# Row-tiled TensorE matmuls over bank pairs in the weight fold and the down projection, with a semaphore hand-over of PSUM banks between row tiles

A Trainium2 kernel in Tile, reviewed for correctness before it was run.

## The reference

~~~python
import jax, jax.numpy as jnp
from jax import lax
import numpy as np
D_MODEL = 1024
BATCH = 1
SEQ = 2048
DEPTH = 1
N_MIXERS = 2
POOL_EXPAND = 2
D_POOL = POOL_EXPAND * D_MODEL
POOL_WINDOWS = (2, 4, 8, 16)
N_POOL_GROUPS = len(POOL_WINDOWS)
POOL_GROUP = D_POOL // N_POOL_GROUPS
HEAD_DIM = 64
N_HEADS = D_MODEL // HEAD_DIM
N_KV = 4
HPG = N_HEADS // N_KV
D_ATT = N_HEADS * HEAD_DIM
D_KV = N_KV * HEAD_DIM
N_BRANCH = 3
CMP_BLOCK = 32
CMP_STRIDE = 16
CMP_HIDDEN = 4 * HEAD_DIM
SEL_BLOCK = 64
SEL_TOPN = 8
WINDOW = 256
Q_BLOCK = 64
NSA_SPLITS = (D_ATT, D_KV, D_KV, D_KV, D_KV, D_KV, D_KV, D_ATT, N_BRANCH * N_HEADS)
NSA_VALUE_SLOTS = (2, 4, 6)
D_NSA_IN = sum(NSA_SPLITS)
N_POOL_LAYERS = (DEPTH + N_MIXERS - 1) // N_MIXERS
N_NSA_LAYERS = DEPTH // N_MIXERS
DN_ALPHA = (2.0 * DEPTH) ** 0.25
DN_BETA = (8.0 * DEPTH) ** -0.25
LN_EPS = 1e-5
NEG_INF = -1e30
FORCE_SCORE = 1e9
kernel_name = 'hybrid_pool_nsa_deepnorm'
def layer_norm(x, g, b):
    xf = x.astype(jnp.float32)
    mu = jnp.mean(xf, axis=-1, keepdims=True)
    var = jnp.mean(jnp.square(xf - mu), axis=-1, keepdims=True)
    y = (xf - mu) * lax.rsqrt(var + LN_EPS) * g.astype(jnp.float32) + b.astype(jnp.float32)
    return y.astype(x.dtype)
def alibi_slopes():
    h = jnp.arange(1, N_HEADS + 1, dtype=jnp.float32)
    return (2.0 ** (-8.0 * h / N_HEADS)).reshape(N_KV, HPG)
def masked_softmax(s, valid):
    p = jax.nn.softmax(jnp.where(valid, s, NEG_INF), axis=-1)
    return jnp.where(valid, p, 0.0)
def pool_mixer(x, w_in, w_grp, scale, w_out):
    B, S, _ = x.shape
    h = x @ w_in
    u, z = h[..., :D_POOL], h[..., D_POOL:]
    u = u.astype(jnp.float32).reshape(B, S, N_POOL_GROUPS, POOL_GROUP)
    csum = jnp.cumsum(u, axis=1)
    t = jnp.arange(S)
    outs = []
    for g, w in enumerate(POOL_WINDOWS):
        c = csum[:, :, g]
        lag = jnp.pad(c, ((0, 0), (w, 0), (0, 0)))[:, :S]
        cnt = jnp.minimum(t + 1, w).astype(jnp.float32)[None, :, None]
        outs.append((c - lag) / cnt - u[:, :, g])
    m = jnp.stack(outs, axis=2).astype(x.dtype)
    m = jnp.einsum('bsgc,gcd->bsgd', m, w_grp).reshape(B, S, D_POOL) * scale
    return (m * jax.nn.silu(z)) @ w_out
def nsa_mixer(x, w_in, pos_k, w1_k, w2_k, pos_v, w1_v, w2_v, w_out):
    B, S, _ = x.shape
    dt = x.dtype
    h = x @ w_in
    q, kc, vc, ks, vs, kw, vw, z, gl = jnp.split(h, np.cumsum(NSA_SPLITS)[:-1].tolist(), axis=-1)
    q = q.reshape(B, S, N_KV, HPG, HEAD_DIM) * (HEAD_DIM ** -0.5)
    kc, vc, ks, vs, kw, vw = [a.reshape(B, S, N_KV, HEAD_DIM) for a in (kc, vc, ks, vs, kw, vw)]
    gates = jax.nn.sigmoid(gl.astype(jnp.float32)).reshape(B, S, N_KV, HPG, N_BRANCH)
    slopes = alibi_slopes()[None, :, :, None, None]
    n_cmp = (S - CMP_BLOCK) // CMP_STRIDE + 1
    cmp_idx = np.arange(n_cmp)[:, None] * CMP_STRIDE + np.arange(CMP_BLOCK)[None, :]
    cmp_end = jnp.asarray(cmp_idx[:, -1], dtype=jnp.int32)
    def compress(a, pos, w1, w2):
        blk = a[:, cmp_idx] + pos[None, None, :, None, :]
        blk = blk.transpose(0, 1, 3, 2, 4).reshape(B, n_cmp, N_KV, CMP_BLOCK * HEAD_DIM)
        return jax.nn.silu(blk @ w1) @ w2
    k_cmp = compress(kc, pos_k, w1_k, w2_k)
    v_cmp = compress(vc, pos_v, w1_v, w2_v)
    n_sel = S // SEL_BLOCK
    top_n = min(SEL_TOPN, n_sel)
    c0 = np.arange(n_cmp)[:, None] * CMP_STRIDE
    j0 = np.arange(n_sel)[None, :] * SEL_BLOCK
    overlap = jnp.asarray((c0 < j0 + SEL_BLOCK) & (c0 + CMP_BLOCK > j0), dtype=jnp.float32)
    ks_blk = ks.reshape(B, n_sel, SEL_BLOCK, N_KV, HEAD_DIM).transpose(0, 3, 1, 2, 4)
    vs_blk = vs.reshape(B, n_sel, SEL_BLOCK, N_KV, HEAD_DIM).transpose(0, 3, 1, 2, 4)
    b_ix = jnp.arange(B)[:, None, None, None]
    g_ix = jnp.arange(N_KV)[None, :, None, None]
    blk_ids = jnp.arange(n_sel)
    in_blk = jnp.arange(SEL_BLOCK)
    kw_pad = jnp.pad(kw, ((0, 0), (WINDOW, 0), (0, 0), (0, 0)))
    vw_pad = jnp.pad(vw, ((0, 0), (WINDOW, 0), (0, 0), (0, 0)))
    win_off = jnp.arange(WINDOW + Q_BLOCK) - WINDOW
    def block(i):
        q0 = i * Q_BLOCK
        qb = lax.dynamic_slice_in_dim(q, q0, Q_BLOCK, axis=1)
        gb = lax.dynamic_slice_in_dim(gates, q0, Q_BLOCK, axis=1)
        t = q0 + jnp.arange(Q_BLOCK)
        dist = t[:, None] - cmp_end[None, :]
        s = jnp.einsum('bqghd,bcgd->bghqc', qb, k_cmp).astype(jnp.float32)
        s = s - slopes * dist.astype(jnp.float32)
        p_cmp = masked_softmax(s, dist >= 0)
        o_cmp = jnp.einsum('bghqc,bcgd->bqghd', p_cmp.astype(dt), v_cmp)
        imp = jnp.einsum('bghqc,cn->bgqn', p_cmp, overlap)
        cur = t // SEL_BLOCK
        forced = (blk_ids[None] == 0) | (blk_ids[None] == cur[:, None]) | (blk_ids[None] == cur[:, None] - 1)
        future = blk_ids[None] > cur[:, None]
        imp = jnp.where(forced, FORCE_SCORE, jnp.where(future, NEG_INF, imp))
        _, sel = lax.top_k(imp, top_n)
        k_g = ks_blk[b_ix, g_ix, sel].reshape(B, N_KV, Q_BLOCK, top_n * SEL_BLOCK, HEAD_DIM)
        v_g = vs_blk[b_ix, g_ix, sel].reshape(B, N_KV, Q_BLOCK, top_n * SEL_BLOCK, HEAD_DIM)
        pos = (sel[..., None] * SEL_BLOCK + in_blk).reshape(B, N_KV, Q_BLOCK, top_n * SEL_BLOCK)
        dist = t[None, None, :, None] - pos
        s = jnp.einsum('bqghd,bgqkd->bghqk', qb, k_g).astype(jnp.float32)
        s = s - slopes * dist[:, :, None].astype(jnp.float32)
        p = masked_softmax(s, (dist >= 0)[:, :, None])
        o_sel = jnp.einsum('bghqk,bgqkd->bqghd', p.astype(dt), v_g)
        kwb = lax.dynamic_slice_in_dim(kw_pad, q0, WINDOW + Q_BLOCK, axis=1)
        vwb = lax.dynamic_slice_in_dim(vw_pad, q0, WINDOW + Q_BLOCK, axis=1)
        spos = q0 + win_off
        dist = t[:, None] - spos[None, :]
        valid = (dist >= 0) & (dist < WINDOW) & (spos[None, :] >= 0)
        s = jnp.einsum('bqghd,bkgd->bghqk', qb, kwb).astype(jnp.float32)
        s = s - slopes * dist.astype(jnp.float32)
        p = masked_softmax(s, valid)
        o_win = jnp.einsum('bghqk,bkgd->bqghd', p.astype(dt), vwb)
        o = gb[..., 0:1] * o_cmp + gb[..., 1:2] * o_sel + gb[..., 2:3] * o_win
        return o.astype(dt).reshape(B, Q_BLOCK, D_ATT)
    o = lax.map(block, jnp.arange(S // Q_BLOCK))
    o = o.transpose(1, 0, 2, 3).reshape(B, S, D_ATT)
    return (o * jax.nn.silu(z)) @ w_out
def setup_inputs(seed: int = 0) -> dict:
    key = jax.random.key(seed)
    k = jax.random.split(key, 16)
    nA, nB = N_POOL_LAYERS, N_NSA_LAYERS
    def nrm(kk, shape, scale):
        return jax.random.normal(kk, shape, jnp.float32) * scale
    pool_col = jnp.asarray(np.concatenate([np.full(D_POOL, DN_BETA), np.ones(D_POOL)]), dtype=jnp.float32)
    nsa_col = jnp.asarray(np.concatenate([np.full(n, DN_BETA if s in NSA_VALUE_SLOTS else 1.0)
                                          for s, n in enumerate(NSA_SPLITS)]), dtype=jnp.float32)
    return {
        'x': nrm(k[0], (BATCH, SEQ, D_MODEL), 1.0),
        'ln_g': 1.0 + nrm(k[1], (DEPTH, D_MODEL), 0.02),
        'ln_b': nrm(k[2], (DEPTH, D_MODEL), 0.02),
        'pool_w_in': nrm(k[3], (nA, D_MODEL, 2 * D_POOL), D_MODEL ** -0.5) * pool_col,
        'pool_w_grp': nrm(k[4], (nA, N_POOL_GROUPS, POOL_GROUP, POOL_GROUP), POOL_GROUP ** -0.5),
        'pool_scale': 1.0 + nrm(k[5], (nA, D_POOL), 0.02),
        'pool_w_out': nrm(k[6], (nA, D_POOL, D_MODEL), D_POOL ** -0.5 * DN_BETA),
        'nsa_w_in': nrm(k[7], (nB, D_MODEL, D_NSA_IN), D_MODEL ** -0.5) * nsa_col,
        'nsa_cmp_pos_k': nrm(k[8], (nB, CMP_BLOCK, HEAD_DIM), 0.02),
        'nsa_cmp_w1_k': nrm(k[9], (nB, CMP_BLOCK * HEAD_DIM, CMP_HIDDEN), (CMP_BLOCK * HEAD_DIM) ** -0.5),
        'nsa_cmp_w2_k': nrm(k[10], (nB, CMP_HIDDEN, HEAD_DIM), CMP_HIDDEN ** -0.5),
        'nsa_cmp_pos_v': nrm(k[11], (nB, CMP_BLOCK, HEAD_DIM), 0.02),
        'nsa_cmp_w1_v': nrm(k[12], (nB, CMP_BLOCK * HEAD_DIM, CMP_HIDDEN), (CMP_BLOCK * HEAD_DIM) ** -0.5),
        'nsa_cmp_w2_v': nrm(k[13], (nB, CMP_HIDDEN, HEAD_DIM), CMP_HIDDEN ** -0.5),
        'nsa_w_out': nrm(k[14], (nB, D_ATT, D_MODEL), D_ATT ** -0.5 * DN_BETA),
    }
def reference(x, ln_g, ln_b, pool_w_in, pool_w_grp, pool_scale, pool_w_out,
              nsa_w_in, nsa_cmp_pos_k, nsa_cmp_w1_k, nsa_cmp_w2_k,
              nsa_cmp_pos_v, nsa_cmp_w1_v, nsa_cmp_w2_v, nsa_w_out):
    for i in range(DEPTH):
        j = i // N_MIXERS
        if i % N_MIXERS == 0:
            y = pool_mixer(x, pool_w_in[j], pool_w_grp[j], pool_scale[j], pool_w_out[j])
        else:
            y = nsa_mixer(x, nsa_w_in[j], nsa_cmp_pos_k[j], nsa_cmp_w1_k[j], nsa_cmp_w2_k[j],
                          nsa_cmp_pos_v[j], nsa_cmp_w1_v[j], nsa_cmp_w2_v[j], nsa_w_out[j])
        x = layer_norm(DN_ALPHA * x + y, ln_g[i], ln_b[i])
    return x
_drawn_inputs = setup_inputs
def setup_inputs(seed=0):
    import zlib
    import numpy as np
    out = dict(_drawn_inputs(seed))
    spreads = {}
    factors = {'ln_b': 2.781, 'pool_scale': 8.0}
    for name, (base, spread) in spreads.items():
        noise = np.random.default_rng([zlib.crc32(name.encode()), seed]).standard_normal(out[name].shape)
        drawn = base * np.exp(spread * noise) if base else spread * noise
        out[name] = __import__('jax').numpy.asarray(drawn.astype(out[name].dtype))
    for name, factor in factors.items():
        out[name] = (out[name] * factor).astype(out[name].dtype)
    return out
~~~

## The kernel before

This version passed the check below.

~~~python
from contextlib import ExitStack
import concourse.bass as bass
import concourse.tile as tile
from concourse import mybir
from concourse._compat import with_exitstack
F32 = mybir.dt.float32
F32R = mybir.dt.float32r
AF = mybir.ActivationFunctionType
OP = mybir.AluOpType
P = 128
S = 2048
D = 1024
DP = 2048
NG = 4
GC = DP // NG
WINDOWS = (2, 4, 8, 16)
ALPHA = 2.0 ** 0.25
EPS = 1e-5
HS = S // 2
KD = D // P
KC = GC // P
NT = DP // P
NP = NT // 2
B = 512
Q = B // 2
OFF = 16
WARM = 19
ORDER = (4, 5, 6, 7, 2, 3, 0, 1)
RIGHT = ((0, "v"), (1, "v"), (4, "z"), (4, "v"), (5, "z"), (5, "v"), (6, "z"), (6, "v"))
W2 = 5
RAW = 6
SCRATCH = 1024
A_SLOT = (0, 1, 6, 2, 3, 4, 5)
class Cell:
    def __init__(self, buf=None):
        self.buf, self.w, self.r = buf, [], []
class Buf:
    def __init__(self, ring, index):
        self.ring, self.index, self.cells, self.users, self.tile = ring, index, {}, [], None
    def __getitem__(self, key):
        if key not in self.cells:
            self.cells[key] = Cell(self)
        return self.cells[key]
class Ring:
    def __init__(self, plan, n, make):
        self.plan, self.n, self.make, self.bufs, self.made = plan, n, make, [], 0
    def take(self, make=None):
        b = Buf(self, len(self.bufs))
        b.make = make or self.make
        b.gate = Op(None, 0, None)
        b.gate.before = [o.gate for o in self.bufs[-1:]]
        if b.index >= self.n:
            b.gate.before += self.bufs[b.index - self.n].users
        b.gate.n = len(self.plan.ops)
        self.plan.ops.append(b.gate)
        self.bufs.append(b)
        return b
class Op:
    def __init__(self, eng, cost, run, size=0):
        self.eng, self.cost, self.run, self.size = eng, cost, run, size
        self.deps, self.succ, self.bufs, self.start, self.before = set(), [], [], None, []
DVE_FIX, DVE_COL = 0.155, 1.04e-3
ACT_FIX, ACT_COL = 0.21, 0.84e-3
MM3 = 0.68
ISSUE = 0.42
RATE = 0.33
LANDING = 2.0
AHEAD = 3.0
SEEN = {"PE": 0.35, "ACT": 0.15, "DVE": 0.15, "POOL": 0.25}
WAIT = 0.15
class Plan:
    def __init__(self):
        self.ops = []
    def add(self, eng, cost, run, R=(), W=(), size=0):
        op = Op(eng, cost, run, size)
        deps = set()
        for c in R:
            deps.update(c.w)
        for c in W:
            deps.update(c.w)
            deps.update(c.r)
        for c in (*R, *W):
            b = c.buf
            if b is not None and b not in op.bufs:
                op.bufs.append(b)
                op.before.append(b.gate)
                if b.index >= b.ring.n:
                    deps.update(b.ring.bufs[b.index - b.ring.n].users)
        for c in R:
            c.r.append(op)
        for c in W:
            c.w, c.r = [op], []
        for b in op.bufs:
            b.users.append(op)
        deps.discard(op)
        op.deps = {d for d in deps if not (d.eng == "PE" and eng == "PE")}
        op.n = len(self.ops)
        self.ops.append(op)
        return op
    def record(self):
        t = 12.0
        for o in self.ops:
            for d in o.deps:
                d.succ.append(o)
            o.then = []
            if o.eng == "PE":
                o.due = t
                t += o.cost
        for o in self.ops:
            for d in o.before:
                d.then.append(o)
            o.then += o.succ
        for o in reversed(self.ops):
            late = min((s.due for s in o.then), default=t + 10 + 1e-3 * o.n)
            if o.eng is None:
                o.due = late
                continue
            gone = LANDING + o.size / RATE / 1e3 if o.size else SEEN[o.eng if isinstance(o.eng, str) else "DVE"]
            late -= o.cost + gone
            o.due = min(o.due, late) if o.eng == "PE" else late
        self.ops = [o for o in self.ops if o.eng is not None]
        engines = ("PE", "ACT", "DVE", "POOL", "SP")
        free = {e: 0.0 for e in engines}
        ready = {e: [] for e in engines}
        pe = [o for o in self.ops if o.eng == "PE"]
        at, bus, done = 0, 0.0, 0
        left = {o: len(o.deps) for o in self.ops}
        est = {o: 0.0 for o in self.ops}
        gone = set()
        for o in self.ops:
            if not o.deps and o.eng != "PE":
                for e in ((o.eng,) if isinstance(o.eng, str) else o.eng):
                    ready[e].append(o)
        def takes(o):
            for b in o.bufs:
                if b.tile is None:
                    for i in range(b.ring.made, b.index + 1):
                        if i >= b.ring.n and any(u.start is None for u in b.ring.bufs[i - b.ring.n].users):
                            return False
            return True
        while done < len(self.ops):
            best = None
            for e in engines:
                if e == "PE":
                    can = [pe[at]] if at < len(pe) and left[pe[at]] == 0 else []
                else:
                    can = ready[e]
                can = [o for o in can if takes(o)]
                if not can:
                    continue
                first = min(max(free[e], est[o], bus - AHEAD if o.size else 0.0) for o in can)
                o = min((o for o in can if est[o] <= first + WAIT), key=lambda o: (o.due, o.n))
                start = max(free[e], est[o])
                if o.size:
                    start = max(start, bus - AHEAD)
                if best is None or start < best[0]:
                    best = (start, e, o)
            assert best is not None, "nothing can run"
            start, e, o = best
            if e == "PE":
                at += 1
            else:
                for r in ((o.eng,) if isinstance(o.eng, str) else o.eng):
                    ready[r].remove(o)
            for b in o.bufs:
                while b.tile is None:
                    r = b.ring
                    r.bufs[r.made].tile = r.bufs[r.made].make()
                    r.made += 1
            if isinstance(o.eng, str):
                o.run()
            else:
                o.run(e)
            free[e] = end = start + o.cost
            o.start = start
            if o.size:
                bus = max(bus, end) + o.size / RATE / 1e3
                end = bus + LANDING
            else:
                end += SEEN[e]
            done += 1
            for s in o.succ:
                est[s] = max(est[s], end)
                left[s] -= 1
                if left[s] == 0 and s.eng != "PE":
                    for r in ((s.eng,) if isinstance(s.eng, str) else s.eng):
                        ready[r].append(s)
        return max(free.values())
@with_exitstack
def pool_mixer_kernel(ctx: ExitStack, tc, x, xT, wuT, wz, wg, scale, wo, ln_g, ln_b, out):
    nc = tc.nc
    plan = Plan()
    const = ctx.enter_context(tc.tile_pool(name="const", bufs=1))
    xp = ctx.enter_context(tc.tile_pool(name="xp", bufs=KD // 2))
    wp = ctx.enter_context(tc.tile_pool(name="wp", bufs=W2))
    rp = ctx.enter_context(tc.tile_pool(name="rp", bufs=RAW))
    zp = ctx.enter_context(tc.tile_pool(name="zp", bufs=2))
    vp = ctx.enter_context(tc.tile_pool(name="vp", bufs=1))
    np_ = ctx.enter_context(tc.tile_pool(name="np", bufs=2))
    sm = ctx.enter_context(tc.tile_pool(name="sm", bufs=4))
    ps = ctx.enter_context(tc.tile_pool(name="ps", bufs=8, space=bass.MemoryType.PSUM))
    dr = ctx.enter_context(tc.tile_pool(name="dr", bufs=1, space=bass.MemoryType.DRAM))
    halo = const.tile([P, NT, OFF], F32, name="halo")
    sc = const.tile([P, NT], F32, name="sc")
    inv = const.tile([P, OFF], F32, name="inv")
    mhalf = const.tile([P, 1], F32, name="mhalf")
    gain = const.tile([P, D], F32, name="gain")
    shift = const.tile([P, D], F32, name="shift")
    wv_d = [dr.tile([P, 2, KD, P], F32, name=f"wv{p}") for p in range(NP)]
    g_d = [[dr.tile([P, 7, B], F32, name=f"g{h}_{p}") for p in range(NP)] for h in range(2)]
    wt_d = [dr.tile([P, 4, B], F32, name=f"wt{k}") for k in range(NP)]
    banks = Ring(plan, 8, lambda: ps.tile([P, B], F32, name="acc"))
    raws = Ring(plan, RAW, lambda: rp.tile([P, 2, B], F32, name="raw"))
    w2s = Ring(plan, W2, lambda: wp.tile([P, 2, 2, B], F32R, name="w2"))
    zr = Ring(plan, 2, lambda: zp.tile([P, 2, HS], F32, name="z"))
    vr = Ring(plan, 1, lambda: vp.tile([P, 2, OFF + HS], F32, name="v"))
    nr = Ring(plan, 2, lambda: np_.tile([P, OFF + HS], F32, name="n"))
    xhs = Ring(plan, KD // 2, lambda: xp.tile([P, 7, B], F32R, name="xh"))
    xls = Ring(plan, KD // 2, lambda: xp.tile([P, 7, B], F32R, name="xl"))
    mvs = Ring(plan, 4, lambda: sm.tile([P, 2], F32, name="mv"))
    rstds = Ring(plan, 4, lambda: sm.tile([P, 1], F32, name="rstd"))
    statss = Ring(plan, 8, lambda: sm.tile([P, 2, 6], F32, name="stats", bufs=8))
    cells = {}
    def cell(*key):
        return cells.setdefault(key, Cell())
    def f32(ap):
        return ap.bitcast(F32)
    def dve(cols, run, R, W):
        return plan.add("DVE", DVE_FIX + DVE_COL * cols, run, R, W)
    def act(cols, run, R, W):
        return plan.add("ACT", ACT_FIX + ACT_COL * cols, run, R, W)
    def dma(kb, run, R, W):
        return plan.add("SP", ISSUE, run, R, W, size=kb)
    def split(cols, hi, lo, src, R, H, L):
        act(cols, lambda: nc.scalar.activation(hi(), src(), AF.Copy), R, H)
        dve(cols, lambda: nc.vector.tensor_sub(lo(), src(), f32(hi())), [*R, *H], L)
    def mm3(o, a, b, first, last, R, W):
        def run():
            (ah, al), (bh, bl), acc = a(), b(), o()
            nc.tensor.matmul(acc, ah, bh, start=first, stop=False, skip_group_check=True)
            nc.tensor.matmul(acc, ah, bl, start=False, stop=False, skip_group_check=True)
            nc.tensor.matmul(acc, al, bh, start=False, stop=last, skip_group_check=True)
        plan.add("PE", MM3, run, R, W)
    def sums(t, a11, a21, a12, a22, cols, C, T):
        dve(cols, lambda: nc.vector.scalar_tensor_tensor(t()[:, 0], a21(), -1.0, a22(), op0=OP.mult, op1=OP.subtract),
            [C[1], C[3]], [T[0]])
        dve(cols, lambda: nc.vector.scalar_tensor_tensor(t()[:, 1], t()[:, 0], -1.0, a11(),
                                                         op0=OP.mult, op1=OP.subtract), [T[0], C[0]], [T[1]])
        dve(cols, lambda: nc.vector.tensor_sub(t()[:, 2], a11(), a21()), [C[0], C[1]], [T[2]])
        dve(cols, lambda: nc.vector.tensor_sub(t()[:, 3], a12(), t()[:, 1]), [C[2], T[1]], [T[3]])
    accs, wgs = {}, {}
    def fold(g, c):
        if c == 0:
            accs[g] = [banks.take() for _ in range(KD)]
        acc = accs[g]
        if c % 2 == 0:
            rg, tg = raws.take(), w2s.take()
            wgs[g] = tg
            r0 = c * P
            fine = g == 0 and c == 0
            for i in range(2):
                dma(256, lambda i=i: nc.sync.dma_start(rg.tile[:, i], wg[g, r0 + i * P:r0 + (i + 1) * P, :]),
                    [], [rg[i]])
                if fine:
                    split(B, lambda i=i: tg.tile[:, 0, i], lambda i=i: tg.tile[:, 1, i], lambda i=i: rg.tile[:, i],
                          [rg[i]], [tg["h", i]], [tg["l", i]])
                if i == 0 and fine:
                    ru, tu = load_u(g, c)
            if not fine:
                split(2 * B, lambda: tg.tile[:, 0], lambda: tg.tile[:, 1], lambda: rg.tile, [rg[0], rg[1]],
                      [tg["h", 0], tg["h", 1]], [tg["l", 0], tg["l", 1]])
                ru, tu = load_u(g, c)
        else:
            ru, tu = load_u(g, c)
        tg, i = wgs[g], c % 2
        for m in range(KD):
            b = m // 4
            cols = slice((m % 4) * P, (m % 4 + 1) * P)
            mm3(lambda m=m: acc[m].tile,
                lambda b=b, cols=cols: (tu.tile[:, 0, b, cols], tu.tile[:, 1, b, cols]),
                lambda: (tg.tile[:, 0, i], tg.tile[:, 1, i]), c == 0, c == KC - 1,
                [tu["h", b], tu["l", b], tg["h", i], tg["l", i]], [acc[m]["d"]])
        if c < KC - 1:
            return
        for half in range(2):
            if g == NG - 1 and half == 1:
                e = vr.take(lambda: vp.tile([P, 2, 2, 4, P], F32, name="v"))
            else:
                e = zr.take(lambda: zp.tile([P, 2, 2, 4, P], F32, name="z"))
            for k in range(4):
                def ev(eng, k=k, e=e, half=half):
                    o = e.tile[:, :, :, k, :]
                    a = acc[half * 4 + k].tile.rearrange("p (q c i) -> p q c i", q=2, c=2)
                    if eng == "ACT":
                        nc.scalar.activation(o, a, AF.Copy)
                    else:
                        nc.vector.tensor_copy(o, a)
                plan.add(("ACT", "DVE"), 0.65, ev, [acc[half * 4 + k]["d"]], [e[k]])
            for q in range(2):
                p = 2 * g + q
                dma(512, lambda q=q, p=p, e=e, half=half: nc.sync.dma_start(wv_d[p][:, :, half * 4:half * 4 + 4, :],
                                                                            e.tile[:, q]),
                    [e[k] for k in range(4)], [cell("wv", p, half)])
    def load_u(g, c):
        ru, tu = raws.take(), w2s.take()
        r = g * GC + c * P
        fine = g == 0 and c == 0
        for b in range(2):
            dma(256, lambda b=b: nc.sync.dma_start(ru.tile[:, b], wuT[r:r + P, b * B:(b + 1) * B]), [], [ru[b]])
            if fine:
                split(B, lambda b=b: tu.tile[:, 0, b], lambda b=b: tu.tile[:, 1, b], lambda b=b: ru.tile[:, b],
                      [ru[b]], [tu["h", b]], [tu["l", b]])
        if not fine:
            split(2 * B, lambda: tu.tile[:, 0], lambda: tu.tile[:, 1], lambda: ru.tile, [ru[0], ru[1]],
                  [tu["h", 0], tu["h", 1]], [tu["l", 0], tu["l", 1]])
        return ru, tu
    xh, xl = {}, {}
    GROUP = (0, 1, 1, 3, 3, 3, 3)
    def x_job(h, k, half):
        ra, rs = nr.take(), nr.take()
        if half == 0:
            xh[h, k], xl[h, k] = xhs.take(), xls.take()
        H, L = xh[h, k], xl[h, k]
        cols = slice(half * Q, (half + 1) * Q)
        def blocks(b):
            return b.tile[:, :4 * Q].rearrange("p (a b) -> p a b", a=4)
        for a in range(2):
            kk = k + a * KD // 2
            src = xT[kk * P:(kk + 1) * P, h * HS:(h + 1) * HS].rearrange("p (a b) -> p a b", a=2)[:, :, cols]
            dma(256, lambda a=a, src=src: nc.sync.dma_start(blocks(ra)[:, 2 * a:2 * a + 2], src), [], [ra[a]])
        C = [ra[0], ra[0], ra[1], ra[1]]
        sums(lambda: blocks(rs), *[lambda i=i: blocks(ra)[:, i] for i in range(4)], Q, C, [rs[i] for i in range(4)])
        for to, frm, n, R in ((0, 0, 1, [ra[0]]), (1, 2, 2, [ra[1]]), (3, 0, 4, [rs[i] for i in range(4)])):
            src = rs if to == 3 else ra
            split(n * Q, lambda to=to, n=n: H.tile[:, to:to + n, cols], lambda to=to, n=n: L.tile[:, to:to + n, cols],
                  lambda src=src, frm=frm, n=n: blocks(src)[:, frm:frm + n], R, [H[to, half]], [L[to, half]])
    zs = {}
    def up(h, p, kind):
        e, o, t1, t2 = (raws.take() for _ in range(4))
        for c, b in enumerate((e, o)):
            if kind == "z":
                dma(512, lambda c=c, b=b: nc.sync.dma_start(b.tile.rearrange("p a b -> p (a b)"), wz[p, c]), [], [b["d"]])
            else:
                dma(512, lambda c=c, b=b: nc.sync.dma_start(b.tile.rearrange("p a b -> p (a b)"),
                                                            wv_d[p][:, c].rearrange("p k i -> p (k i)")),
                    [cell("wv", p, 0), cell("wv", p, 1)], [b["d"]])
        w = [w2s.take() for _ in range(4)]
        def sp(i, src, R, n=2):
            split(n * B, lambda: w[i].tile[:, 0, :n], lambda: w[i].tile[:, 1, :n], src, R, [w[i]["h"]], [w[i]["l"]])
        sp(0, lambda: e.tile, [e["d"]])
        dve(B, lambda: nc.vector.tensor_sub(t1.tile[:, 0], e.tile[:, 0], o.tile[:, 0]), [e["d"], o["d"]], [t1[0]])
        dve(B, lambda: nc.vector.tensor_add(t1.tile[:, 1], o.tile[:, 1], t1.tile[:, 0]), [o["d"], t1[0]], [t1[1]])
        sp(1, lambda: t1.tile, [t1[0], t1[1]])
        dve(B, lambda: nc.vector.tensor_sub(t2.tile[:, 0], o.tile[:, 1], o.tile[:, 0]), [o["d"]], [t2[0]])
        dve(B, lambda: nc.vector.tensor_sub(t2.tile[:, 1], e.tile[:, 1], t1.tile[:, 1]), [e["d"], t1[1]], [t2[1]])
        sp(2, lambda: t2.tile, [t2[0], t2[1]])
        sp(3, lambda: o.tile[:, 1:2], [o["d"]], 1)
        acc = {b: banks.take() for b in "YVX"}
        if kind == "z":
            zs[p] = me = zr.take()
            off = 0
        else:
            me = vr.take()
            off = OFF
            if h == 0:
                plan.add("POOL", 0.2, lambda: nc.gpsimd.memset(me.tile[:, :, :OFF], 0.0), [], [me["o"]])
            else:
                plan.add("POOL", 0.3, lambda: nc.gpsimd.tensor_copy(me.tile[:, :, :OFF], halo[:, 2 * p:2 * p + 2, :]),
                         [cell("halo", p)], [me["o"]])
        fin = AF.Silu if kind == "z" else AF.Copy
        def dest(c, half):
            return me.tile[:, c, off + half * B:off + (half + 1) * B]
        def product(j, b, i, n, start):
            slot = A_SLOT[j - 1]
            for k in range(4):
                cols = slice(k * P, (k + 1) * P)
                H, L = xh[h, k], xl[h, k]
                mm3(lambda: acc[b].tile, lambda cols=cols: (w[i].tile[:, 0, n, cols], w[i].tile[:, 1, n, cols]),
                    lambda H=H, L=L: (H.tile[:, slot], L.tile[:, slot]), start and k == 0, k == 3,
                    [w[i]["h"], w[i]["l"], *[X[GROUP[slot], q] for X in (H, L) for q in range(2)]], [acc[b]["d"]])
        def copy(c, half, b, func=AF.Copy):
            act(B, lambda: nc.scalar.activation(dest(c, half), acc[b].tile, func), [acc[b]["d"]], [me[c, half]])
        def add(c, half, b):
            dve(B, lambda: nc.vector.tensor_add(dest(c, half), dest(c, half), acc[b].tile),
                [acc[b]["d"], me[c, half]], [me[c, half]])
        product(1, "Y", 0, 0, True)
        act(B, lambda: nc.scalar.activation(acc["X"].tile, acc["Y"].tile, AF.Copy), [acc["Y"]["d"]], [acc["X"]["d"]])
        product(5, "V", 1, 0, True)
        copy(1, 1, "V")
        product(6, "X", 1, 1, False)
        copy(1, 0, "X")
        product(2, "Y", 0, 1, False)
        copy(0, 0, "Y", fin)
        product(7, "X", 2, 0, False)
        add(1, 1, "X")
        product(3, "V", 3, 0, False)
        add(1, 0, "V")
        product(4, "X", 2, 1, False)
        copy(0, 1, "X", fin)
        if kind == "z":
            act(2 * B, lambda: nc.scalar.activation(me.tile[:, 1], me.tile[:, 1], fin), [me[1, 0], me[1, 1]],
                [me[1, 0], me[1, 1]])
            return
        win = WINDOWS[p // 2]
        z = zs[p]
        if h == 0:
            plan.add("POOL", 0.3, lambda: nc.gpsimd.tensor_copy(halo[:, 2 * p:2 * p + 2, :], me.tile[:, :, HS:]),
                     [me[0, 1], me[1, 1]], [cell("halo", p)])
        for c in range(2):
            V = [me["o"], me[c, 0], me[c, 1]]
            t = 2 * p + c
            cur = None
            if win == 2:
                cur = n = nr.take()
                dve(HS, lambda n=n, c=c: nc.vector.tensor_sub(n.tile[:, OFF:], me.tile[:, c, OFF - 1:OFF + HS - 1],
                                                              me.tile[:, c, OFF:]), V, [n["d"]])
                if h == 0:
                    dve(1, lambda n=n: nc.vector.memset(n.tile[:, OFF:OFF + 1], 0.0), [n["d"]], [n["d"]])
            else:
                d = 1
                while d < win:
                    n = nr.take()
                    def shifted(n=n, s=cur, d=d, c=c):
                        a = me.tile[:, c] if s is None else s.tile
                        lo = OFF - (win - 2 * d)
                        nc.vector.tensor_add(n.tile[:, lo:], a[:, lo:], a[:, lo - d:OFF + HS - d])
                    dve(HS, shifted, V if cur is None else [cur["d"]], [n["d"]])
                    cur = n
                    d *= 2
                if h == 0:
                    dve(OFF, lambda n=n: nc.vector.scalar_tensor_tensor(
                        n.tile[:, OFF:OFF + win - 1], n.tile[:, OFF:OFF + win - 1], float(win), inv[:, :win - 1],
                        op0=OP.mult, op1=OP.mult), [n["d"], cell("inv")], [n["d"]])
                dve(HS, lambda n=n, c=c: nc.vector.scalar_tensor_tensor(
                    n.tile[:, OFF:], n.tile[:, OFF:], 1.0 / win, me.tile[:, c, OFF:], op0=OP.mult, op1=OP.subtract),
                    [n["d"], *V], [n["d"]])
            dve(HS * 1.04, lambda n=n, c=c, t=t: nc.vector.scalar_tensor_tensor(
                z.tile[:, c], n.tile[:, OFF:], sc[:, t:t + 1], z.tile[:, c], op0=OP.mult, op1=OP.mult),
                [n["d"], cell("sc"), z[c, 0], z[c, 1]], [z[c, 0], z[c, 1]])
        def t():
            return me.tile.rearrange("p a b -> p (a b)")[:, :4 * B].rearrange("p (a b) -> p a b", a=4)
        T = [me["t", i] for i in range(4)]
        for c in T:
            c.r = [u for k in ("o", (0, 0), (0, 1), (1, 0), (1, 1)) for u in (*me[k].r, *me[k].w)]
        sums(t, lambda: z.tile[:, 0, :B], lambda: z.tile[:, 0, B:], lambda: z.tile[:, 1, :B], lambda: z.tile[:, 1, B:],
             B, [z[0, 0], z[0, 1], z[1, 0], z[1, 1]], T)
        dma(256, lambda: nc.sync.dma_start(g_d[h][p][:, 0], z.tile[:, 0, :B]), [z[0, 0]], [cell("g", h, p, 0)])
        dma(512, lambda: nc.sync.dma_start(g_d[h][p][:, 1:3], z.tile[:, 1].rearrange("p (a b) -> p a b", a=2)),
            [z[1, 0], z[1, 1]], [cell("g", h, p, 1), cell("g", h, p, 2)])
        for i in (0, 2):
            dma(512, lambda i=i: nc.sync.dma_start(g_d[h][p][:, 3 + i:5 + i], t()[:, i:i + 2]), [T[i], T[i + 1]],
                [cell("g", h, p, 3 + i), cell("g", h, p, 4 + i)])
    def right_sums(k):
        u, v = raws.take(), raws.take()
        for a, b in enumerate((u, v)):
            r = (2 * k + a) * P
            dma(512, lambda r=r, b=b: nc.sync.dma_start(b.tile, wo[r:r + P, :].rearrange("p (a b) -> p a b", a=2)),
                [], [b[0], b[1]])
        b11, b12, b21, b22 = (lambda: u.tile[:, 0]), (lambda: u.tile[:, 1]), (lambda: v.tile[:, 0]), (lambda: v.tile[:, 1])
        dve(B, lambda: nc.vector.tensor_sub(b11(), b11(), b12()), [u[0], u[1]], [u[0]])
        dve(B, lambda: nc.vector.tensor_sub(b12(), b22(), b12()), [u[1], v[1]], [u[1]])
        dve(B, lambda: nc.vector.tensor_add(b22(), b22(), b11()), [v[1], u[0]], [v[1]])
        dve(B, lambda: nc.vector.tensor_sub(b21(), b21(), b22()), [v[0], v[1]], [v[0]])
        dma(512, lambda: nc.sync.dma_start(wt_d[k][:, 0:2], u.tile), [u[0], u[1]], [cell("wt", k, 0), cell("wt", k, 1)])
        dma(512, lambda: nc.sync.dma_start(wt_d[k][:, 2:4], v.tile), [v[0], v[1]], [cell("wt", k, 2), cell("wt", k, 3)])
    def down(h):
        Z = [banks.take() for _ in range(4)]
        Y = [banks.take() for _ in range(4)]
        places = [zr.take(), zr.take(), vr.take()]
        stats = {(half, m): statss.take() for half in range(2) for m in range(4)}
        def row(half, m):
            if half == 0:
                b = places[m // 2]
                return b, lambda: b.tile[:, m % 2]
            if m < 2:
                b = places[2]
                return b, lambda: b.tile[:, m, :D]
            b = places[1 + m]
            return b, lambda: b.tile[:, :D]
        def load_rows(rows):
            for half, m in rows:
                if half == 1 and m >= 2:
                    places.append(nr.take())
                b, r = row(half, m)
                r0 = h * HS + half * B + m * P
                dma(512, lambda r=r, r0=r0: nc.sync.dma_start(r(), x[r0:r0 + P, :]), [], [b[half, m, 0], b[half, m, 1]])
        def load(j, k, raw):
            even, odd = (wo[(2 * k + a) * P:(2 * k + a + 1) * P, :] for a in range(2))
            one, two = slice(0, B), slice(B, D)
            t = wt_d[k]
            right, R = {1: (even[:, one], []), 2: (odd[:, one], []), 3: (odd[:, two], []),
                        4: (t[:, 2], [cell("wt", k, 2)]), 5: (t[:, 0], [cell("wt", k, 0)]),
                        6: (t[:, 3], [cell("wt", k, 3)]), 7: (t[:, 1], [cell("wt", k, 1)])}[j]
            slot = A_SLOT[j - 1]
            dma(256, lambda: nc.sync.dma_start(raw.tile[:, 0], g_d[h][k][:, slot]), [cell("g", h, k, slot)], [raw[0]])
            dma(256, lambda: nc.sync.dma_start(raw.tile[:, 1], right), R, [raw[1]])
        def step_of(j, k):
            raw, w = raws.take(), w2s.take()
            load(j, k, raw)
            split(2 * B, lambda: w.tile[:, 0], lambda: w.tile[:, 1], lambda: raw.tile, [raw[0], raw[1]], [w["h"]], [w["l"]])
            return (lambda: (w.tile[:, 0, 0], w.tile[:, 1, 0])), (lambda: (w.tile[:, 0, 1], w.tile[:, 1, 1])), [w["h"], w["l"]]
        def spare_step(j, k, b):
            raw = raws.take()
            load(j, k, raw)
            split(2 * B, lambda: b.tile[:, 0:2], lambda: b.tile[:, 2:4], lambda: raw.tile, [raw[0], raw[1]],
                  [b["h"]], [b["l"]])
            return (lambda: (b.tile[:, 0], b.tile[:, 2])), (lambda: (b.tile[:, 1], b.tile[:, 3])), [b["h"], b["l"]]
        def rest_step(j, k, bs):
            raw = raws.take()
            load(j, k, raw)
            for i, b in enumerate(bs):
                split(B, lambda b=b: b.tile[:, 4], lambda b=b: b.tile[:, 5], lambda i=i: raw.tile[:, i], [raw[i]],
                      [b["h2"]], [b["l2"]])
            return ((lambda: (bs[0].tile[:, 4], bs[0].tile[:, 5])), (lambda: (bs[1].tile[:, 4], bs[1].tile[:, 5])),
                    [b[c] for b in bs for c in ("h2", "l2")])
        def mm(bank, ops, m, first, last):
            left, right, R = ops
            cols = slice(m * P, (m + 1) * P)
            mm3(lambda: bank[m].tile, lambda: tuple(a[:, cols] for a in left()), right, first, last, R, [bank[m]["d"]])
        def read(j, m):
            half, n = {1: (0, 0), 2: (0, 0), 6: (0, 1), 5: (1, 1), 7: (1, 1), 3: (0, 1), 4: (1, 0)}[j]
            bank = (Z if j in (2, 5, 3) else Y)[m]
            b, r = row(half, m)
            c = b[half, m, n]
            cols = slice(n * B, (n + 1) * B)
            if j in (1, 6, 5, 4):
                dve(B, lambda: nc.vector.scalar_tensor_tensor(r()[:, cols], r()[:, cols], ALPHA, bank.tile,
                                                              op0=OP.mult, op1=OP.add), [bank["d"], c], [c])
            else:
                dve(B, lambda: nc.vector.tensor_add(r()[:, cols], r()[:, cols], bank.tile), [bank["d"], c], [c])
            if j in (2, 7, 3, 4):
                st = stats[half, m]
                dve(B, lambda: nc.vector.bn_stats(st.tile[:, n, :], r()[:, cols]), [c], [st[n]])
        def norm(half, m):
            b, r = row(half, m)
            st, mv, rstd = stats[half, m], mvs.take(), rstds.take()
            c = [b[half, m, 0], b[half, m, 1]]
            dve(64, lambda: nc.vector.bn_aggr(mv.tile, st.tile.rearrange("p a b -> p (a b)")), [st[0], st[1]], [mv["d"]])
            dve(1, lambda: nc.vector.tensor_scalar_add(rstd.tile, mv.tile[:, 1:2], EPS), [mv["d"]], [rstd["d"]])
            plan.add("POOL", 1.4, lambda: nc.gpsimd.tensor_tensor(rstd.tile, rstd.tile, mhalf, op=OP.pow),
                     [rstd["d"], cell("mhalf")], [rstd["d"]])
            dve(1.04 * D, lambda: nc.vector.scalar_tensor_tensor(r(), r(), mv.tile[:, 0:1], gain, op0=OP.subtract,
                                                                 op1=OP.mult), [mv["d"], cell("gain"), st[0], st[1], *c], c)
            dve(1.04 * D, lambda: nc.vector.scalar_tensor_tensor(r(), r(), rstd.tile, shift, op0=OP.mult, op1=OP.add),
                [rstd["d"], cell("shift"), *c], c)
            r0 = h * HS + half * B + m * P
            dma(512, lambda: nc.sync.dma_start(out[r0:r0 + P, :], r()), c, [])
        def add_x(m):
            b, r = row(1, m)
            dve(B, lambda: nc.vector.scalar_tensor_tensor(Y[m].tile, r()[:, :B], ALPHA, Y[m].tile, op0=OP.mult,
                                                          op1=OP.add), [Y[m]["d"], b[1, m, 0]], [Y[m]["d"]])
        def last_norm(m, pieces):
            b, r = row(1, m)
            st, mv, rstd = stats[1, m], mvs.take(), rstds.take()
            dve(B, lambda: nc.vector.bn_stats(st.tile[:, 0, :], Y[m].tile), [Y[m]["d"]], [st[0]])
            dve(64, lambda: nc.vector.bn_aggr(mv.tile, st.tile.rearrange("p a b -> p (a b)")), [st[0], st[1]], [mv["d"]])
            dve(1, lambda: nc.vector.tensor_scalar_add(rstd.tile, mv.tile[:, 1:2], EPS), [mv["d"]], [rstd["d"]])
            plan.add("POOL", 1.4, lambda: nc.gpsimd.tensor_tensor(rstd.tile, rstd.tile, mhalf, op=OP.pow),
                     [rstd["d"], cell("mhalf")], [rstd["d"]])
            for n in range(2):
                cols = slice(n * B, (n + 1) * B)
                dve(B, lambda n=n, cols=cols: nc.vector.scalar_tensor_tensor(
                    r()[:, cols], Y[m].tile if n == 0 else r()[:, cols], mv.tile[:, 0:1], gain[:, cols],
                    op0=OP.subtract, op1=OP.mult),
                    [mv["d"], cell("gain"), st[0], st[1], Y[m]["d"], b[1, m, n]], [b[1, m, n]])
            r0 = h * HS + B + m * P
            for lo, hi in pieces:
                cols = slice(lo, hi)
                c = b[1, m, "out", lo]
                c.w = [*b[1, m, 0].w, *b[1, m, 1].w]
                dve(hi - lo, lambda cols=cols: nc.vector.scalar_tensor_tensor(
                    r()[:, cols], r()[:, cols], rstd.tile, shift[:, cols], op0=OP.mult, op1=OP.add),
                    [rstd["d"], cell("shift"), c], [c])
                dma((hi - lo) // 2, lambda cols=cols: nc.sync.dma_start(out[r0:r0 + P, cols], r()[:, cols]), [c], [])
        load_rows([(0, m) for m in range(4)] + [(1, 0), (1, 1)])
        n = 0
        for j in (1, 2, 6, 5, 7) if h == 1 else (1, 2, 6, 5, 7, 3, 4):
            bank = Z if j in (2, 5, 3) else Y
            if j == 5:
                load_rows([(1, 2), (1, 3)])
            for i, k in enumerate(ORDER):
                ops = step_of(j, k)
                for m in range(4):
                    mm(bank, ops, m, i == 0 and j in (1, 2, 5), i == NP - 1)
                n += 1
                if h == 0 and n % 3 == 0 and n // 3 <= 8:
                    x_job(1, (n // 3 - 1) // 2, (n // 3 - 1) % 2)
            for m in range(4):
                read(j, m)
                if j == 3:
                    norm(0, m)
                if j == 4:
                    norm(1, m)
        if h == 0:
            return
        spare = [(xhs if i % 2 == 0 else xls).take() for i in range(8)]
        ops = {}
        for i, k in enumerate(ORDER):
            ops[3, k] = spare_step(3, k, spare[i])
        for i, k in enumerate(ORDER):
            ops[4, k] = rest_step(4, k, spare[2 * i:2 * i + 2]) if i < 4 else step_of(4, k)
        for m in range(4):
            add_x(m)
        for m in range(4):
            for j, bank in ((3, Z), (4, Y)):
                for i, k in enumerate(ORDER):
                    mm(bank, ops[j, k], m, False, i == NP - 1)
                if j == 3:
                    read(j, m)
                    norm(0, m)
                else:
                    last_norm(m, ((0, D),) if m < 3 else ((0, 384), (384, 768), (768, D)))
    def constants():
        nc.vector.memset(mhalf, -0.5)
    plan.add("POOL", 0.3, lambda: nc.gpsimd.iota(inv, pattern=[[1, OFF]], base=1, channel_multiplier=0,
                                                 allow_small_or_imprecise_dtypes=True), [], [cell("inv")])
    dve(OFF, lambda: nc.vector.reciprocal(inv, inv), [cell("inv")], [cell("inv")])
    dve(1, constants, [], [cell("mhalf")])
    for g in range(NG):
        for c in range(KC):
            fold(g, c)
            i = g * KC + c
            if i % 2 == 0:
                x_job(0, i // 4, i // 2 % 2)
    dma(8, lambda: nc.sync.dma_start(sc, scale), [], [cell("sc")])
    dve(4, lambda: nc.vector.tensor_scalar_mul(sc[:, :GC // P], sc[:, :GC // P], 0.5), [cell("sc")], [cell("sc")])
    dma(512, lambda: nc.sync.dma_start(gain, ln_g.to_broadcast([P, D])), [], [cell("gain")])
    dma(512, lambda: nc.sync.dma_start(shift, ln_b.to_broadcast([P, D])), [], [cell("shift")])
    for h in range(2):
        for i, p in enumerate(ORDER):
            for kind in "zv":
                up(h, p, kind)
                if h == 0 and (i, kind) in RIGHT:
                    right_sums(ORDER[RIGHT.index((i, kind))])
        down(h)
    warm = const.tile([P, 2 * P], mybir.dt.bfloat16, name="warm")
    tiny = const.tile([P, 1], F32, name="tiny")
    nc.vector.memset(warm, 0.0)
    nc.vector.memset(tiny, 0.0)
    nc.scalar.activation(tiny, tiny, AF.Silu)
    acc = ps.tile([P, B], F32, name="acc")
    for i in range(WARM):
        nc.tensor.matmul(acc[:, :2 * P], warm[:, :P], warm, start=True, stop=True)
    plan.record()
_OUT = (1, S, D)
def kernel(**inputs):
    import numpy as np
    import concourse.bacc as bacc
    from concourse.bass_utils import run_bass_kernel_spmd
    x = np.asarray(inputs["x"])[0]
    w_in = np.asarray(inputs["pool_w_in"])[0]
    wz = w_in[:, DP:].reshape(KD, P, NP, 2, P).transpose(2, 3, 1, 0, 4).reshape(NP, 2, P, KD * P)
    host = {
        "x": x,
        "xT": x.T,
        "wuT": w_in[:, :DP].T,
        "wz": wz,
        "wg": np.asarray(inputs["pool_w_grp"])[0],
        "scale": np.asarray(inputs["pool_scale"])[0].reshape(NT, P).T,
        "wo": np.asarray(inputs["pool_w_out"])[0],
        "ln_g": np.asarray(inputs["ln_g"])[0:1],
        "ln_b": np.asarray(inputs["ln_b"])[0:1],
    }
    nc = bacc.Bacc("TRN2", target_bir_lowering=False, num_devices=1, dynamic_dma_scratch_size=SCRATCH)
    arrays, args = {}, {}
    for name, a in host.items():
        a = np.ascontiguousarray(a)
        arrays[f"in_{name}"] = a
        args[name] = nc.dram_tensor(f"in_{name}", a.shape, mybir.dt.from_np(a.dtype), kind="ExternalInput").ap()
    out = nc.dram_tensor("out_y", _OUT, F32, kind="ExternalOutput").ap()
    with tile.TileContext(nc) as tc:
        pool_mixer_kernel(tc, **args, out=out.rearrange("b s d -> (b s) d"))
    r = run_bass_kernel_spmd(nc, [arrays], core_ids=[0])
    return r.results[0]["out_y"]
~~~

## The change

The three-term fp32r matmuls of the fold and of most down products are cut into two 64-row halves placed at row tiles 0 and 64. Each half works on a different PSUM bank of a pair, so one row tile can load its weights while the other streams. A second visit swaps the halves so that every bank receives the full contraction. A GpSimd nop that waits for the first visit orders the bank's change of row tile, and the swap alternates between steps so that only one such hand-over is needed per step. The down loop now consumes two k-steps per trip, and the spacing of the second half's x jobs is adjusted to match.

~~~diff
--- before.py
+++ after.py
@@ -240,8 +240,35 @@
             nc.tensor.matmul(acc, ah, bh, start=first, stop=False, skip_group_check=True)
             nc.tensor.matmul(acc, ah, bl, start=False, stop=False, skip_group_check=True)
             nc.tensor.matmul(acc, al, bh, start=False, stop=last, skip_group_check=True)
         plan.add("PE", MM3, run, R, W)
+    SYNC = mybir.DependencyInfo(mybir.DependencyClass.Sync, mybir.DependencyReason.DATA)
+    passed = {}
+    def pair(banks2, lefts, right, swap, first, last, hand, R):
+        def run():
+            bh, bl = right()
+            both = [(bank.tile, left()) for bank, left in zip(banks2, lefts)]
+            gates = [passed.pop(bank, None) for bank in banks2]
+            end = []
+            for i, (x, y) in enumerate(((0, 0), (0, 1), (1, 0))):
+                for half in range(2):
+                    n = half ^ swap
+                    acc, w = both[n]
+                    rows = slice(half * P // 2, (half + 1) * P // 2)
+                    ins = nc.tensor.matmul(acc, w[x][rows], (bh, bl)[y][rows], start=first and i == 0,
+                                           stop=last and i == 2, skip_group_check=True,
+                                           tile_position=(half * P // 2, 0)).ins
+                    if i == 0 and gates[n]:
+                        tc.add_manual_dep(ins, gates[n], SYNC, reason="bank")
+                    if i == 2:
+                        end.append(ins.name)
+            if hand:
+                gate = nc.gpsimd.nop().ins
+                for name in end:
+                    tc.add_manual_dep(gate, name, SYNC, reason="bank")
+                for bank in banks2:
+                    passed[bank] = gate.name
+        plan.add("PE", MM3, run, R, [bank["d"] for bank in banks2])
     def sums(t, a11, a21, a12, a22, cols, C, T):
         dve(cols, lambda: nc.vector.scalar_tensor_tensor(t()[:, 0], a21(), -1.0, a22(), op0=OP.mult, op1=OP.subtract),
             [C[1], C[3]], [T[0]])
         dve(cols, lambda: nc.vector.scalar_tensor_tensor(t()[:, 1], t()[:, 0], -1.0, a11(),
@@ -272,15 +299,16 @@
                 ru, tu = load_u(g, c)
         else:
             ru, tu = load_u(g, c)
         tg, i = wgs[g], c % 2
-        for m in range(KD):
-            b = m // 4
-            cols = slice((m % 4) * P, (m % 4 + 1) * P)
-            mm3(lambda m=m: acc[m].tile,
-                lambda b=b, cols=cols: (tu.tile[:, 0, b, cols], tu.tile[:, 1, b, cols]),
-                lambda: (tg.tile[:, 0, i], tg.tile[:, 1, i]), c == 0, c == KC - 1,
-                [tu["h", b], tu["l", b], tg["h", i], tg["l", i]], [acc[m]["d"]])
+        visits = [(b, m, t) for t in range(2) for b in range(2) for m in range(2)]
+        if g == 0 and c == 0:
+            visits.sort(key=lambda v: v[0])
+        for b, m, t in visits:
+            lefts = [lambda b=b, cols=slice(n * P, (n + 1) * P): (tu.tile[:, 0, b, cols], tu.tile[:, 1, b, cols])
+                     for n in (m, m + 2)]
+            pair([acc[4 * b + m], acc[4 * b + m + 2]], lefts, lambda: (tg.tile[:, 0, i], tg.tile[:, 1, i]), t ^ i,
+                 c == 0 and t == 0, c == KC - 1 and t == 1, t == 0, [tu["h", b], tu["l", b], tg["h", i], tg["l", i]])
         if c < KC - 1:
             return
         for half in range(2):
             if g == NG - 1 and half == 1:
@@ -516,8 +544,16 @@
         def mm(bank, ops, m, first, last):
             left, right, R = ops
             cols = slice(m * P, (m + 1) * P)
             mm3(lambda: bank[m].tile, lambda: tuple(a[:, cols] for a in left()), right, first, last, R, [bank[m]["d"]])
+        def two_steps(bank, steps, swap, first, last):
+            for t in range(2):
+                for m in range(2):
+                    for s, (left, right, R) in enumerate(steps):
+                        lefts = [lambda left=left, cols=slice(n * P, (n + 1) * P): tuple(a[:, cols] for a in left())
+                                 for n in (m, m + 2)]
+                        pair([bank[m], bank[m + 2]], lefts, right, t ^ swap, first and t == 0 and s == 0,
+                             last and t == 1 and s == 1, t == 0 and s == 1, R)
         def read(j, m):
             half, n = {1: (0, 0), 2: (0, 0), 6: (0, 1), 5: (1, 1), 7: (1, 1), 3: (0, 1), 4: (1, 0)}[j]
             bank = (Z if j in (2, 5, 3) else Y)[m]
             b, r = row(half, m)
@@ -577,15 +613,13 @@
         for j in (1, 2, 6, 5, 7) if h == 1 else (1, 2, 6, 5, 7, 3, 4):
             bank = Z if j in (2, 5, 3) else Y
             if j == 5:
                 load_rows([(1, 2), (1, 3)])
-            for i, k in enumerate(ORDER):
-                ops = step_of(j, k)
-                for m in range(4):
-                    mm(bank, ops, m, i == 0 and j in (1, 2, 5), i == NP - 1)
+            for i in range(0, NP, 2):
+                two_steps(bank, [step_of(j, k) for k in ORDER[i:i + 2]], i // 2 % 2, i == 0 and j in (1, 2, 5), i == NP - 2)
                 n += 1
-                if h == 0 and n % 3 == 0 and n // 3 <= 8:
-                    x_job(1, (n // 3 - 1) // 2, (n // 3 - 1) % 2)
+                if h == 0 and n % 2 == 0 and n // 2 <= 8:
+                    x_job(1, (n // 2 - 1) // 2, (n // 2 - 1) % 2)
             for m in range(4):
                 read(j, m)
                 if j == 3:
                     norm(0, m)
~~~

## The check

The check is the build for the chip, then a run in the instruction-level simulator with its race detector on. The run must end, and the outputs must be finite and agree with the reference within bounds. The ways it can end:

A. it passes
B. a data race: two accesses to the same memory (SBUF, PSUM or DRAM) that nothing orders, a PSUM bank conflict among them
C. a semaphore race: a wait that different increments can meet, or an increment or clear that is not ordered with a wait and can change what the wait sees
D. deadlock or hang: instructions wait on each other for ever, whether the build finds the cycle, the simulator stops, or the run times out
E. NaN or inf turns up in an output or on the way
F. wrong values: finite, but they differ from the reference by more than the check allows
G. a read of memory that was never written or still holds another tile's data, or an access out of bounds
H. the build refuses the kernel: no space, an operand or instruction that the hardware rules do not allow, or a check of the builder such as low-precision accumulation
I. the chip stops the program with an error

## The review, before the run

**PSUM banks and row tiles (highest risk).** The Trainium skill's page on PSUM says two TensorE writes from different row tiles of one tiling mode into one bank and quadrant collide, so each such change of row tile on a bank needs completion ordering.

- In `pair`, half `h` writes bank `n = half ^ swap`. With swap 0, tile 0 writes the first bank and tile 64 the second; swap 1 exchanges them. Within one call the two tiles never share a bank.
- Fold uses `t ^ i` with `i = c % 2`. The swaps run 0,1 | 1,0 | 0,1 | 1,0, so the tile on a bank changes only between t=0 and t=1.
- Down uses `i // 2 % 2`, giving 0,1 | 1,0 | 0,1 | 1,0 over four trips. The next `j` starts at 0 again, and a DVE `read` lies between.
- Each change has a gate. At t=0, `hand` creates the nop, which depends on both `end` matmuls. At t=1 the first matmul of each bank (`i == 0 and gates[n]`) waits on it.
- `passed.pop` consumes the gate exactly once. In `two_steps` it is set only at s==1 and popped at t==1, s==0. The PE list runs in program order, so the dictionary is used in order.
- The nop is on Pool and waits for matmul completion, so it is not the unsafe trailing nop on the producing engine. The edges run from the later instruction to the earlier one's name.

**Full-array against half-array matmuls.** `up` and the tail of `down(1)` still use `mm3`. Each crossing has an ACT or DVE read of the bank between, ordered by semaphore. The exception is the warm-up tile, whose slot passes to one of the first eight accumulators with no such read between. The full-array matmul shares rows with either half, so order should hold.

**Arithmetic.** Over t=0 and t=1 each (bank, half) pair occurs once with terms hh, hl and lh, so the contraction is complete. `start` is set once per bank (first, t=0, s=0, i=0). `stop` is set only in the last visit. `acc[4*b+n]` with `cols` from `n` matches the old mapping. The lambdas bind `left`, `b` and `cols` by default argument, and `i` and `tg` are not rebound afterwards. All 512 columns still get their written bits, so `X` seeded by ACT in `up` and `add_x` accumulate as before.

**Rings.** Two `w2` and two `raw` buffers are taken before the PE ops of a trip, against 5 and 6 slots. The users of the buffer n places back are already added.

**x jobs against `nr` (suspicious).** `n` now counts pairs. `j == 5` starts at n=12, after six jobs. `load_rows([(1, 2), (1, 3)])` then takes both `nr` buffers, and jobs 7 and 8 (n=14, 16) take from the same two-slot ring afterwards.

- Of the rows' users, job 7's recorded `deps` see only the row load. However, `takes` checks all users at record time, so the jobs are emitted only after the row's output DMA has been emitted.
- The rows' users depend on products 5, 7 and 4 and never on an x job. The first PE consumer is `up(1, ...)`, later in PE order. There is no cycle, only a likely PE stall.
- Each Buf is its own tile, so Tile supplies the real waits.

**Deadlock through Pool.** Pool also holds the `pow` of the norms. Those depend on earlier products than the nops queued behind them. Every edge points to an earlier emission.

**Operands.** K=64 slices start at partitions 0 and 64, the output starts at partition 0, and the position `(half * P // 2, 0)` agrees. M=128 and N=512 fit one bank. Whether the builder accepts fp32r with a row tile is not shown by the code.

**Semaphores.** About 160 extra nops are added. Tile tracks sequencers apart from engines, so Pool compute and nops should not confuse a wait.

Least trust: the `pair` hand-over, as the race detector models it, including the change from the full-array warm-up.

A 0.69, B 0.11, C 0.03, D 0.06, E 0.01, F 0.03, G 0.01, H 0.05, I 0.01

Forecast: A.

## The result

The version passed the check.

## An earlier try

An earlier version of this change failed with a data race:

~~~text
PsumBankConflict: PSUM bank conflict (core 0): PE WRITE(acc_177) and the earlier PE WRITE(acc_177) both use PSUM bank 6, partitions 0-31, and nothing orders them: the earlier instruction is PE instruction #44 and engine PE is only synchronized with PE instructions through #0. PSUM collision: two Tensor Engine matmuls from different row tiles (stationary operands at SBUF partitions 64 and 0, tiling mode 64x128) write the same PSUM bank quadrant (partitions 0-127 and 0-127) without ordering. The PE array runs different row tiles of one tiling mode concurrently; on trn2 this is NRT error 1004 (PSUM_COLLISION) at 4 or more fp32 columns per matmul and silently wrong sums at 1-2 columns. Order the two with a semaphore wait, or put them on different banks. (neuron-cc's scheduler fences such pairs, in a pass concourse does not run; Tile serializes the accesses to each PSUM bank.)
Prior Instruction I-183 :  PE Matmult out=[dt.float32@acc_177_set:[[512, 128], [1, 512]]] in=[dt.float32r@w2_162_set+131072:[[2048, 64], [1, 512]], dt.float32r@w2_166_set+132352:[[2048, 64], [1, 128]]] start_tensor_calc=False stop_tensor_calc=False tile_size=(64, 128) tile_position=(64, 0) 
[cut]
~~~

From that version to this one:

~~~diff
--- before.py
+++ after.py
@@ -241,18 +241,33 @@
             nc.tensor.matmul(acc, ah, bl, start=False, stop=False, skip_group_check=True)
             nc.tensor.matmul(acc, al, bh, start=False, stop=last, skip_group_check=True)
         plan.add("PE", MM3, run, R, W)
-    def mm3_pair(oa, ob, aa, ab, b, swap, first, last, R, W):
+    SYNC = mybir.DependencyInfo(mybir.DependencyClass.Sync, mybir.DependencyReason.DATA)
+    passed = {}
+    def pair(banks2, lefts, right, swap, first, last, hand, R):
         def run():
-            (bh, bl) = b()
-            both = [(oa(), aa()), (ob(), ab())]
+            bh, bl = right()
+            both = [(bank.tile, left()) for bank, left in zip(banks2, lefts)]
+            gates = [passed.pop(bank, None) for bank in banks2]
+            end = []
             for i, (x, y) in enumerate(((0, 0), (0, 1), (1, 0))):
                 for half in range(2):
-                    o, w = both[half ^ swap]
+                    n = half ^ swap
+                    acc, w = both[n]
                     rows = slice(half * P // 2, (half + 1) * P // 2)
-                    nc.tensor.matmul(o, w[x][rows], (bh, bl)[y][rows], start=first and i == 0, stop=last and i == 2,
-                                     skip_group_check=True, tile_position=(half * P // 2, 0))
-        plan.add("PE", MM3, run, R, W)
-    PAIRS = ((0, 2, 0), (1, 3, 0), (0, 2, 1), (1, 3, 1))
+                    ins = nc.tensor.matmul(acc, w[x][rows], (bh, bl)[y][rows], start=first and i == 0,
+                                           stop=last and i == 2, skip_group_check=True,
+                                           tile_position=(half * P // 2, 0)).ins
+                    if i == 0 and gates[n]:
+                        tc.add_manual_dep(ins, gates[n], SYNC, reason="bank")
+                    if i == 2:
+                        end.append(ins.name)
+            if hand:
+                gate = nc.gpsimd.nop().ins
+                for name in end:
+                    tc.add_manual_dep(gate, name, SYNC, reason="bank")
+                for bank in banks2:
+                    passed[bank] = gate.name
+        plan.add("PE", MM3, run, R, [bank["d"] for bank in banks2])
     def sums(t, a11, a21, a12, a22, cols, C, T):
         dve(cols, lambda: nc.vector.scalar_tensor_tensor(t()[:, 0], a21(), -1.0, a22(), op0=OP.mult, op1=OP.subtract),
             [C[1], C[3]], [T[0]])
@@ -285,13 +300,14 @@
         else:
             ru, tu = load_u(g, c)
         tg, i = wgs[g], c % 2
-        for b in range(2):
-            for m, n, swap in PAIRS:
-                left = [lambda b=b, cols=slice(a * P, (a + 1) * P): (tu.tile[:, 0, b, cols], tu.tile[:, 1, b, cols])
-                        for a in (m, n)]
-                mm3_pair(lambda b=b, m=m: acc[4 * b + m].tile, lambda b=b, n=n: acc[4 * b + n].tile, *left,
-                         lambda: (tg.tile[:, 0, i], tg.tile[:, 1, i]), swap, c == 0 and not swap, c == KC - 1 and swap == 1,
-                         [tu["h", b], tu["l", b], tg["h", i], tg["l", i]], [acc[4 * b + m]["d"], acc[4 * b + n]["d"]])
+        visits = [(b, m, t) for t in range(2) for b in range(2) for m in range(2)]
+        if g == 0 and c == 0:
+            visits.sort(key=lambda v: v[0])
+        for b, m, t in visits:
+            lefts = [lambda b=b, cols=slice(n * P, (n + 1) * P): (tu.tile[:, 0, b, cols], tu.tile[:, 1, b, cols])
+                     for n in (m, m + 2)]
+            pair([acc[4 * b + m], acc[4 * b + m + 2]], lefts, lambda: (tg.tile[:, 0, i], tg.tile[:, 1, i]), t ^ i,
+                 c == 0 and t == 0, c == KC - 1 and t == 1, t == 0, [tu["h", b], tu["l", b], tg["h", i], tg["l", i]])
         if c < KC - 1:
             return
         for half in range(2):
@@ -529,12 +545,14 @@
             left, right, R = ops
             cols = slice(m * P, (m + 1) * P)
             mm3(lambda: bank[m].tile, lambda: tuple(a[:, cols] for a in left()), right, first, last, R, [bank[m]["d"]])
-        def mm_rows(bank, ops, first, last):
-            left, right, R = ops
-            for m, n, swap in PAIRS:
-                a, b = (lambda cols=slice(i * P, (i + 1) * P): tuple(t[:, cols] for t in left()) for i in (m, n))
-                mm3_pair(lambda m=m: bank[m].tile, lambda n=n: bank[n].tile, a, b, right, swap, first and not swap,
-                         last and swap == 1, R, [bank[m]["d"], bank[n]["d"]])
+        def two_steps(bank, steps, swap, first, last):
+            for t in range(2):
+                for m in range(2):
+                    for s, (left, right, R) in enumerate(steps):
+                        lefts = [lambda left=left, cols=slice(n * P, (n + 1) * P): tuple(a[:, cols] for a in left())
+                                 for n in (m, m + 2)]
+                        pair([bank[m], bank[m + 2]], lefts, right, t ^ swap, first and t == 0 and s == 0,
+                             last and t == 1 and s == 1, t == 0 and s == 1, R)
         def read(j, m):
             half, n = {1: (0, 0), 2: (0, 0), 6: (0, 1), 5: (1, 1), 7: (1, 1), 3: (0, 1), 4: (1, 0)}[j]
             bank = (Z if j in (2, 5, 3) else Y)[m]
@@ -596,12 +614,11 @@
             bank = Z if j in (2, 5, 3) else Y
             if j == 5:
                 load_rows([(1, 2), (1, 3)])
-            for i, k in enumerate(ORDER):
-                ops = step_of(j, k)
-                mm_rows(bank, ops, i == 0 and j in (1, 2, 5), i == NP - 1)
+            for i in range(0, NP, 2):
+                two_steps(bank, [step_of(j, k) for k in ORDER[i:i + 2]], i // 2 % 2, i == 0 and j in (1, 2, 5), i == NP - 2)
                 n += 1
-                if h == 0 and n % 3 == 0 and n // 3 <= 8:
-                    x_job(1, (n // 3 - 1) // 2, (n // 3 - 1) % 2)
+                if h == 0 and n % 2 == 0 and n // 2 <= 8:
+                    x_job(1, (n // 2 - 1) // 2, (n // 2 - 1) % 2)
             for m in range(4):
                 read(j, m)
                 if j == 3:
~~~

## Which parts matter

Each of these was run through the same check:

- the change without its part at lines 276 to 282 (from `for m in range(KD):`) of the kernel before: passed the check

## Why

**A bank's change of row tile.** This is the riskiest place, and the earlier try decides it. That version also split each product into halves at row tiles 0 and 64, but it put no wait between the visits. The check stopped it with "two Tensor Engine matmuls from different row tiles … write the same PSUM bank quadrant … without ordering". It added that PE was "only synchronized with PE instructions through #0". So program order on PE did not count as order between the two row tiles.

The passing version adds that order. At t=0 with `hand` set, `pair` issues `gate = nc.gpsimd.nop().ins`. The gate depends on the last matmul of both halves, collected in `end`. At t=1 the first matmul on each bank takes `tc.add_manual_dep(ins, gates[n], SYNC, reason="bank")`. The path is PE completion, then the Pool nop, then PE again. Later matmuls of the visit follow their gated first one on PE.

**No change left without a gate.** A gate exists only between t=0 and t=1, so a change anywhere else would need some other ordering.

- In the fold, `t ^ i` with `i = c % 2` gives 0,1 | 1,0 | 0,1 | 1,0 over the four c of a group.
- In `down`, `i // 2 % 2` gives the same sequence over the four trips of one j, and the next j begins at 0 again.

The earlier try restarted each step at swap 0 after ending at 1. With that order kept, the gates would have missed the changes at the step boundaries. The tool rule quoted above would then still apply at each step boundary inside a group or a product; this variant was not run.

**The gate reaches the right visit.** In `two_steps` the gate is set only at t=0, s=1, and `passed.pop(bank, None)` takes it at t=1, s=0. Between the two lie only visits to the other bank pair for m=0, or to the first pair for m=1. Setting it at s=0 instead would let the s=1 visit of t=0 take it, and the t=1 visit would find nothing (not run).

**Numerics.** In each step a bank receives rows 0–63 and rows 64–127 once, each with the three terms. `start` is true at `i == 0` of a bank's first visit at c == 0 in the fold, and of its first visit in products 1, 2 and 5 in `down`; the other products add onto the bank. K is halved but M stays 128 and N stays 512, so that start covers the whole bank on all quadrants, as the Trainium skill's page "PSUM — Partial Sum Buffer" describes the zero region.

**Full-array neighbours.** Between the paired matmuls and the `mm3` of `up`, or of the tail of `down(1)`, an ACT or DVE access to the bank intervenes: `ev`, `read` or `add_x`, and `copy` or `add` where a bank goes from `up` to `down`. Only the warm-up bank passes from full-array matmuls to halves without such an access. The tool text speaks of row tiles "of one tiling mode", and the check did not object.

**The x jobs.** `j == 5` begins at n=12, after six jobs. The two rows loaded there take both `nr` buffers, and the last two jobs, at n=14 and n=16, queue behind them. The rows are freed by the output DMAs of `norm(1, 2)` and `norm(1, 3)`. These depend on products 5, 7 and 4 and, through the row loads, on the sixth job's release of the `nr` buffers, but on neither of the last two jobs, so there is no cycle. `takes` holds the jobs back until the rows' users have been recorded.

**The part left out.** With the fold kept on `mm3`, the rest still passed. So the paired `down` and the new x-job spacing stand without the fold's pairs.

**Not settled.** Gates, visit order and alternation came in together, so no run separates them. The trip of the earlier conflict is not counted out here. The new spacing was never run against the old one with everything else equal.

## On a chip

The pass leaves open whether the Pool nop hand-over, and the warm-up bank's step from full-array to half-array matmuls with no other engine's access between, are collision-free on silicon. The Trainium skill's page "PSUM — Partial Sum Buffer" reports collisions between row tiles of one tiling mode and says nothing of that step between modes. Nothing shown tells whether the split saves time.

## The review in hindsight

The forecast was right, and the deciding step was to write out the swaps: "The swaps run 0,1 | 1,0 | 0,1 | 1,0, so the tile on a bank changes only between t=0 and t=1." Together with "Each change has a gate", this closes exactly the conflict on which the earlier try failed. Counting the set and pop of `passed` showed that the gate reaches the visit that needs it.

The x-job step was also sound in its conclusion, though its "never on an x job" is too wide: the row loads wait for the sixth job to release the `nr` buffers. It saw that the rows now enter the `nr` ring before the last two jobs, and it followed the rows' users far enough to exclude a cycle.

One real weakness is the warm-up bank. "order should hold" rests on the remark that the full array shares rows with either half, which no printed line or page confirms as an ordering. The rule the review had quoted covers two different row tiles, and the skill page reports its measurement for one tiling mode; that leaves the step between modes unmeasured, not shown to be safe.

## What to carry to other kernels

When matmuls are split over row tiles, list for every PSUM bank the sequence of row tiles that write it, over all trips. Each change of tile within one tiling mode, where both matmuls write the same bank and quadrant, needs a path of waits from the earlier matmul's completion to the later matmul, or an explicit drain between them, because program order on the Tensor Engine did not satisfy the check. Look at step boundaries as well as the change inside a step: alternating the order removes a change that would otherwise need its own wait.
